# A change to a kernel

A Trainium2 kernel in raw Bass. Each change is traced through the code before it is run; then its result is given, and at the end why.

## The inputs

From the reference program:

~~~python
D_MODEL = 2048
BATCH = 1
SEQ = 256
DEPTH = 1
Q_BLOCK = 128
HEAD_WIDTH = 128
MLA_HEADS = (D_MODEL // 2) // HEAD_WIDTH
MLA_NOPE_DIM = 128
MLA_ROPE_DIM = 64
MLA_V_DIM = 128
MLA_QK_DIM = MLA_NOPE_DIM + MLA_ROPE_DIM
MLA_Q_RANK = 768
MLA_KV_RANK = 512
MLA_WIDTH = MLA_HEADS * MLA_V_DIM
FOX_HEADS = (D_MODEL // 2) // HEAD_WIDTH
FOX_HEAD_DIM = HEAD_WIDTH
FOX_WIDTH = FOX_HEADS * FOX_HEAD_DIM
D_MIX = MLA_WIDTH + FOX_WIDTH
ROPE_THETA = 10000.0
NORM_EPS = 1e-6
IN_SPLITS = (MLA_Q_RANK, MLA_KV_RANK, MLA_ROPE_DIM, MLA_WIDTH,
             FOX_WIDTH, FOX_WIDTH, FOX_WIDTH, FOX_HEADS, FOX_WIDTH)
D_IN = (MLA_Q_RANK + MLA_KV_RANK + MLA_ROPE_DIM + MLA_WIDTH
        + 4 * FOX_WIDTH + FOX_HEADS)
HEAD_DIM = 128
HEADS_PER_GROUP = 4
DILATED_GROUPS = ((128, 1), (512, 4), (2048, 16))
N_ATT_GROUPS = 3
N_ATT_HEADS = N_ATT_GROUPS * HEADS_PER_GROUP
ATT_WIDTH = N_ATT_HEADS * HEAD_DIM
ATT_OUT_WIDTH = HEADS_PER_GROUP * HEAD_DIM
ROPE_DIM = HEAD_DIM // 4
def setup_inputs(seed=0):
    out = dict(first_inputs(seed))
    for name, value in second_inputs(seed + 1).items():
        if name != "x":
            out[name + "_2"] = value
    return out
def setup_inputs(seed=0):
    import zlib
    import numpy as np
    out = dict(_drawn_inputs(seed))
    spreads = {}
    factors = {'g_q_latent': 8.0,
     'g_kv_latent': 5.775,
     'g_post': 3.767,
     'ffn1_norm_2': 3.575,
     'mix_norm_2': 2.919,
     'sg_ln_g_2': 6.772,
     'sg_ln_b_2': 30.933,
     'sg_b_2': 4.781,
     'ffn2_norm_2': 4.054,
     'b_forget': 57.032}
    for name, (base, spread) in spreads.items():
        noise = np.random.default_rng([zlib.crc32(name.encode()), seed]).standard_normal(out[name].shape)
        drawn = base * np.exp(spread * noise) if base else spread * noise
        out[name] = __import__('jax').numpy.asarray(drawn.astype(out[name].dtype))
    for name, factor in factors.items():
        out[name] = (out[name] * factor).astype(out[name].dtype)
    return out
~~~

## The kernel

This version passes the check below. Parts that the changes do not touch are left out, as marked.

~~~python
import math
from contextlib import ExitStack
import concourse.bass as bass
from concourse import mybir
F32 = mybir.dt.float32
F32R = mybir.dt.float32r
I32 = mybir.dt.int32
ACT = mybir.ActivationFunctionType
ALU = mybir.AluOpType
AX = mybir.AxisListType
P = 128
D = 2048
SEQ = 256
HALVES = SEQ // P
W = 512
KD = D // P
# ... lines 17 to 47 left out
TILES = 2
RING = 4
AHEAD = 3
G_D = KD // TILES
GAINS = {"pre": 0, "lat": 16, "ffn1": 26, "mix": 42, "ffn2": 58, "sg_b": 74}
GAIN_ROWS = 86
NORMS = ("pre", "q", "kv", "post", "ffn1", "mix", "ln", "ffn2", "final")
# ... lines 55 to 78 left out
X_OPENED, POST_OPENED = 0, 4
# ... lines 80 to 87 left out
def raw_target(group):
    n = 16 * (group // RING + 1)
    if group >= LAT2_FIRST:
        n += 16 * ((min(group, LAT2_END - RING + group % RING) - LAT2_FIRST) // RING + 1)
    return n
class Place:
    def __init__(self):
        self.n = dict(group=0, unit=0, job=0, chunk=0, ready=0, score=0, value=0, turn=0)
# ... lines 96 to 111 left out
def build(nc, x, positions, w_in, w_uq, w_ukv, b_forget, w_out, g_post, ffn1_w_gate_2, ffn1_w_up_2,
# ... lines 113 to 115 left out
    with ctx:
# ... lines 117 to 123 left out
        act_hi, top = place_at("act_hi", [P, KD, SEQ], F32R, top)
        act_lo, top = place_at("act_lo", [P, KD, SEQ], F32R, top)
        raw, top = place_at("raw", [P, RING, TILES, W], F32, top)
# ... lines 127 to 235 left out
        raw_in = [sem(f"raw_in{i}") for i in range(RING)]
# ... lines 237 to 243 left out
        x_half = [sem(f"x_half{h}") for h in range(HALVES)]
# ... lines 245 to 247 left out
        post_part, second_chunk = sem("post_part"), sem("second_chunk")
# ... lines 249 to 275 left out
        after_mix_in = after_ffn1 + 15 * G_D
        after_mixer = after_mix_in + CHUNKS * (2 * G_D + 8) + CHUNKS * G_D
        @block.sync
        def _(sp):
            at = Place()
            def load(w, k, col, width=W, extra=None):
                slot = at.n["group"] % RING
                if at.n["group"] >= RING:
                    sp.wait_ge(lo_ready, at.target("group", 1 - RING))
                rows = w[k * TILES * P:(k + 1) * TILES * P, :].rearrange("(t p) n -> p t n", p=P)
                main = width - (HEADS if extra is not None else 0)
                cols = slice(col, col + main) if isinstance(col, int) else bass.ds(col, main)
                sp.dma_start(raw[:, slot, :, 0:main], rows[:, :, cols]).then_inc(raw_in[slot], 16)
                if extra is not None:
                    sp.dma_start(raw[:, slot, :, main:width],
                                 rows[:, :, extra:extra + HEADS]).then_inc(raw_in[slot], 16)
                at.n["group"] += 1
            def unit(w, groups, col, width=W, extra=None):
                for k in range(groups):
                    load(w, k, col, width, extra)
                at.n["unit"] += 1
            def ffn(w_gate, w_up, w_down):
                for i in at.loop(sp, FF_CHUNKS, dict(group=2 * G_D, unit=2)):
                    unit(w_gate, G_D, i * W)
                    unit(w_up, G_D, i * W)
                for c in range(CHUNKS):
                    unit(w_down, KF // TILES, c * W)
# ... lines 303 to 309 stand in the diff
                    sp.dma_start(xres[:, :, k * W:(k + 1) * W],
                                 x[:, k * W:(k + 1) * W].rearrange("(h p) n -> p h n", p=P)).then_inc(x_in[k], 16)
            unit(w_in, G_D, W)
            unit(w_in, G_D, 2 * W, LAT2, extra=C_FL)
            for c in range(3):
                unit(w_uq, QR // P // TILES, c * W)
            for c in range(4):
                unit(w_ukv, KVR // P // TILES, c * W)
            for c in range(6):
                unit(w_in, G_D, C_FQ + c * W)
            for c in range(2):
                unit(w_in, G_D, C_GM + c * W)
            for c in range(2):
                unit(w_in, G_D, C_GF + c * W)
            for c in range(CHUNKS):
                unit(w_out, G_D, c * W)
            ffn(ffn1_w_gate_2, ffn1_w_up_2, ffn1_w_down_2)
            unit(w_in_2, G_D, 0)
            for i in at.loop(sp, 4, dict(group=2 * G_D, unit=2)):
                unit(w_in_2, G_D, i * (2 * W) + W)
                unit(w_in_2, G_D, i * (2 * W) + 2 * W)
            for c in range(3):
                unit(w_in_2, G_D, W2_VS + c * W)
            for c in range(3):
                unit(w_in_2, G_D, W2_U + c * W)
            def merge_chunk(col):
                unit(w_in_2, G_D, col + W2_GA)
# ... lines 337 to 340 left out
            for i in at.loop(sp, CHUNKS - 1, dict(group=2 * G_D + 8, unit=4)):
# ... lines 342 to 345 left out
            assert at.n["group"] == ALL_GROUPS
# ... lines 347 to 355 left out
        def _(pool):
# ... lines 357 to 378 left out
            for part in range(2):
                pool.dma_start(nc_rows[part][:], nc_dram[part * (HEADS // 2):(part + 1) * (HEADS // 2), :]
# ... lines 381 to 423 left out
        def _(pe):
            at = Place()
            def groups(count, hi, lo, width=W, opening_from=None, between=None, ends_by_half=0):
                if at.n["unit"] >= 2:
                    pe.wait_ge(acc_free[at.n["unit"] % 2], at.target("unit", 0, 2, 2))
                if at.n["chunk"] and opening_from is None:
                    pe.wait_ge(chunk_split, at.target("chunk"))
                pair = acc[at.n["unit"] % 2]
                first_group = at.n["group"]
                def product(left, right, j, t, half):
                    return nc.tensor.matmul(
                        pair[:, half, 0:width], left[:, j * TILES + t, half * P:(half + 1) * P],
                        right[:, (first_group + j) % RING, t, 0:width],
                        start=right is whi and left is hi and (j, t) == (0, 0),
                        stop=right is wlo and (j, t) == (count - 1, TILES - 1), skip_group_check=True)
                def half_group(j, half):
                    ahead = first_group + j + 1 - at.n["group"]
                    pe.wait_ge(hi_ready, at.target("group", ahead))
                    if opening_from is not None:
                        pe.wait_ge(half_hi, opening_from + TILES * half + j + 1)
                    for t in range(TILES):
                        product(hi, whi, j, t, half)
                    if opening_from is not None:
                        pe.wait_ge(half_lo, opening_from + TILES * half + j + 1)
                    for t in range(TILES):
                        product(lo, whi, j, t, half)
                    pe.wait_ge(lo_ready, at.target("group", ahead))
                    for t in range(TILES):
# ... lines 452 to 461 stand in the diff
                for j in range(opens, count - ends_by_half):
                    pe.wait_ge(hi_ready, at.target("group", 1))
                    for t in range(TILES):
                        for half in range(HALVES):
                            product(hi, whi, j, t, half)
                    for t in range(TILES):
                        for half in range(HALVES):
                            product(lo, whi, j, t, half)
                    pe.wait_ge(lo_ready, at.target("group", 1))
                    for t in range(TILES):
                        for half in range(HALVES):
                            last = product(hi, wlo, j, t, half)
                    last.then_inc(group_used, 1)
                    at.n["group"] += 1
                    yield j
                for j in range(count - ends_by_half, count):
                    last = half_group(j, 0)
                if ends_by_half:
                    last.then_inc(half_used, 1)
                for j in range(count - ends_by_half, count):
                    half_group(j, 1).then_inc(group_used, 1)
                    at.n["group"] += 1
                    yield j
                at.n["unit"] += 1
            def job(blocks):
                bank = at.n["job"] % 2
# ... lines 488 to 493 left out
            def transpose_chunk(src, col=0, tiles=4, from_input=None):
                if from_input is None:
                    pe.wait_ge(chunk_ready, at.target("ready", 1))
                    at.n["ready"] += 1
# ... lines 498 to 503 left out
                at.n["chunk"] += 1
            def transpose_part(half, part):
                job([(P, slice(t * P, (t + 1) * P), xres[:, half, (TILES * part + t) * P:(TILES * part + t + 1) * P])
                     for t in range(TILES)])
            def h_turns():
                at.n["chunk"] += 1
            def exchanged(chunks=1):
                at.n["ready"] += chunks
                at.n["chunk"] += chunks
# ... lines 513 to 523 left out
            def chunk_is_split():
                pe.wait_ge(chunk_split, at.target("chunk"))
# ... lines 526 to 528 left out
            def keep_warm(count):
                for _ in range(count):
                    nc.tensor.matmul(s_ps[:, 0:P], ones[:], ones[:], start=True, stop=True, skip_group_check=True)
            def opened(j):
                if j == 1:
                    pe.wait_ge(chunk_split, at.n["chunk"] - 1)
                elif j % 2 == 0:
                    later = min(j + 1, CHUNKS) - (j * TILES // 4 + 1)
                    pe.wait_ge(chunk_split, at.n["chunk"] - later)
# ... lines 538 to 583 left out
                    values([(pt1, kv[:, :, h * 2 * P + P:(h + 1) * 2 * P])])
            def fox_step(step, h):
                if step == "scores":
                    landed(EX_FOX + 3)
                    copied(5)
                    scores(lambda tok, keys: [(head_rows(fox_rows[h // 4], h % 4, tok),
                                               head_keys(fox_back[2 + h // 4], h % 4, keys))])
                elif step == "probs":
                    pe.wait_ge(probs_ready, HEADS + h + 1)
                    probs(s1)
                else:
                    values([(pt1, fox[:, :, 2 * FOX + h * P:2 * FOX + (h + 1) * P])])
            def mix_step(step, h, g):
                if step == "scores":
                    landed(EX_MIX + 5)
                    copied(8)
                    scores(lambda tok, keys: [(head_rows(mix_rows[g], h, tok),
                                               head_keys(mix_back[GROUPS_M + g], h, keys))])
                elif step == "probs":
                    if g == 0:
                        pe.wait_ge(probs_ready, 2 * HEADS + h + 1)
                    probs(s2[:, g, :])
                else:
                    values([(pt2[:, i, :], v2[:, :, (i * PER_GROUP + h) * P:(i * PER_GROUP + h + 1) * P])
                            for i in range(GROUPS_M)])
            pe.wait_ge(ones_ready, 1)
            keep_warm(9)
# ... lines 611 to 626 stand in the diff
            for j in groups(G_D, act_hi, act_lo):
                if j == 3:
                    transpose_chunk(lat, 0)
            for j in groups(G_D, act_hi, act_lo, LAT2):
                if j == 3:
                    transpose_chunk(lat, W)
            for c in range(3):
                for j in groups(QR // P // TILES, lat_hi, lat_lo):
                    if (c, j) == (0, 0):
                        transpose_chunk(lat, 2 * W, 2)
            for c in range(4):
                for j in groups(KVR // P // TILES, lat_hi[:, 6:10, :], lat_lo[:, 6:10, :]):
                    pass
            def attention_at(n):
                if n == 2:
                    pe.wait_ge(rope_ready, 3)
                    job([(ROPE, slice(half * P, half * P + P), lat[:, half, QR + KVR:QR + KVR + ROPE])
                         for half in range(HALVES)]
                        + [(P, slice(SEQ + half * P, SEQ + half * P + P), lat[:, half, QR + KVR - ROPE:QR + KVR + ROPE])
                           for half in range(HALVES)])
                for where, step, h in MLA_STEPS:
                    if where == n:
                        mla_step(step, h)
                if n == 42:
                    pe.wait_ge(forget_v, 3)
                    pe.wait_ge(fix_in, 16)
# ... lines 653 to 668 left out
            for c in range(6):
                for j in groups(G_D, act_hi, act_lo):
                    if n == 0:
                        for u in (8, 9):
                            pe.wait_ge(acc_free[u % 2], 2 * (u // 2 + 1))
                    attention_at(n)
                    n += 1
            for c in range(4):
                for j in groups(G_D, act_hi, act_lo):
                    if (c, j) == (0, 0):
                        for u in (14, 15):
                            pe.wait_ge(acc_free[u % 2], 2 * (u // 2 + 1))
                    attention_at(n)
                    n += 1
                    if (c, j) == (3, 7):
                        exchanged(CHUNKS - 2)
            for c in range(CHUNKS):
                for j in groups(G_D, o_hi, o_lo, ends_by_half=4 if c == CHUNKS - 1 else 0):
                    if c == CHUNKS - 1 and j == 5:
                        pe.wait_ge(post_part, 1)
                        for part in range(2):
                            transpose_part(0, part)
                    if c == 0 and j == 0:
                        attention_at(n)
                    if c == 0 and j == 3:
                        exchanged()
                        chunk_is_split()
                        transpose_chunk(o_sb, 3 * W)
                    if c == 0 and j == 5:
# ... lines 698 to 711 stand in the diff
                        if j in (0, 2, 4):
                            opening(j // 2 + 1)
                        if j in (1, 3, 5):
                            pe.wait_ge(chunk_split, chunks_split + (j + 1) // 2 + 1)
                    if not first_one and j == 3:
                        exchanged()
                        chunk_is_split()
                        transpose_chunk(xres, 3 * W)
                    if not first_one and j == 5:
                        chunk_is_split()
                for j in groups(G_D, act_hi, act_lo):
                    pass
                for i in at.loop(pe, FF_CHUNKS - 1, dict(group=2 * G_D, unit=2, chunk=1)):
                    for j in groups(G_D, act_hi, act_lo):
                        if j == 3:
                            h_turns()
                    for j in groups(G_D, act_hi, act_lo):
                        pass
                for c in range(CHUNKS):
                    for j in groups(KF // TILES, h_hi, h_lo, ends_by_half=4 if not first_one and c == CHUNKS - 1 else 0):
                        if j == 3:
                            if c == 0:
                                h_turns()
                            elif first_one:
                                exchanged()
                        if c == 0 and j == KF // TILES - 3:
                            chunk_is_split()
            ffn(True)
            for j in groups(G_D, act_hi, act_lo):
# ... lines 741 to 744 left out
            for i in at.loop(pe, 4, dict(group=2 * G_D, unit=2)):
                for c in range(2):
                    for j in groups(G_D, act_hi, act_lo):
                        pass
            n = -2 * G_D
            for c in range(6):
                for j in groups(G_D, act_hi, act_lo):
# ... lines 752 to 771 left out
            def merge_chunk(first_one):
                for j in groups(G_D, act_hi, act_lo):
# ... lines 774 to 780 left out
                for j in groups(G_D, act_hi, act_lo):
# ... lines 782 to 786 left out
            for i in at.loop(pe, CHUNKS - 1, dict(group=2 * G_D + 8, unit=4, chunk=1, ready=1)):
# ... lines 788 to 799 left out
        def _(act):
            at = Place()
            at.n["ready"] = -CHUNKS
            copies = [0]
            def split_hi(n):
                m = at.n["group"] + n
                if at.turn is None and m >= ALL_GROUPS:
                    return
                width = LAT2 if LAT2_FIRST <= m < LAT2_END else W
                slot = m % RING
                target = raw_target(m)
                if at.turn is not None:
                    target = target + at.turn * (16 * at.adds["group"] // RING)
                act.wait_ge(raw_in[slot], target)
                if m >= RING:
                    act.wait_ge(group_used, at.target("group", n + 1 - RING))
                nc.scalar.activation(whi[:, slot, :, 0:width], raw[:, slot, :, 0:width],
                                     ACT.Copy).then_inc(hi_ready, 1)
            def groups(count, last_split=True):
                for j in range(count):
                    if last_split or j < count - 1:
                        split_hi(AHEAD)
                    at.n["group"] += 1
                    yield j
                at.n["unit"] += 1
            def unit_ready():
                act.wait_ge(group_used, at.target("group"))
            def pair():
                return acc[at.n["unit"] % 2], acc_free[at.n["unit"] % 2]
            def chunk_hi(hi, tile, gain=None, tiles=4):
# ... lines 830 to 844 left out
                at.n["chunk"] += 1
                at.n["ready"] += 1
            def part_hi(half, part, gain):
                bank = at.n["job"] % 2
                act.wait_ge(tr_done, at.n["job"] + 1)
                for t in range(TILES):
                    k = TILES * part + t
                    last = nc.scalar.activation(act_hi[:, k, half * P:(half + 1) * P], tr[bank][:, t * P:(t + 1) * P],
                                                ACT.Copy, scale=gains[:, gain + k:gain + k + 1])
                last.then_inc(half_hi, 1)
                at.n["job"] += 1
                if (half, part) == (1, 1):
                    at.n["chunk"] += 1
                    at.n["ready"] += 1
# ... lines 859 to 868 left out
            def turned_hi(hi, tile, back, gain=None):
# ... lines 870 to 884 left out
                at.n["chunk"] += 1
            def opening(j, gain):
                if j < CHUNKS:
                    chunk_hi(act_hi, 4 * j, gain + 4 * j)
# ... lines 889 to 903 left out
            def scaled(norm, half):
                n = NORMS.index(norm)
                return rs[:, n, half:half + 1]
            def copy_out(dest, cols, norm, width=W):
                unit_ready()
                a, free = pair()
                nc.scalar.activation(dest[:, 0, cols], a[:, 0, 0:width], ACT.Copy,
                                     scale=scaled(norm, 0)).then_inc(free, 1)
            def activate(dest, func, norm):
                unit_ready()
                a, free = pair()
                for half in range(HALVES):
                    last = nc.scalar.activation(dest[:, half, :], a[:, half, :], func, scale=scaled(norm, half))
                    last.then_inc(free, 1)
            def norm_ready(norm):
                act.wait_ge(rs_ready, NORMS.index(norm) + 1)
            def job_out(dest, src_cols, rows=P):
                bank = at.n["job"] % 2
                act.wait_ge(tr_done, at.n["job"] + 1)
                nc.scalar.activation(dest, tr[bank][0:rows, src_cols], ACT.Copy).then_inc(tr_free[bank], 1)
                at.n["job"] += 1
            def softmax(src_of, scale):
                at.n["value"] += 1
                act.wait_ge(max_ready, at.n["value"])
                for qb in range(2):
                    last = nc.scalar.activation(src_of[qb], src_of[qb], ACT.Exp, bias=soft[:, 1, qb:qb + 1],
# ... lines 930 to 944 stand in the diff
            for j in groups(G_D):
                if j == 0:
                    opening(3, GAINS["pre"])
                if j == 1:
                    act.dma_start(fix[:, P:544], fixed[:, P:544]).then_inc(fix_in, 16)
                if j == 2:
                    act.dma_start(pos_i[:], positions.rearrange("a (h p) -> p (a h)", p=P),
                                  allow_slow_non_contiguous=True).then_inc(pos_in, 16)
                if j == 6:
                    take_root("pre")
            at.n["unit"] -= 1
            norm_ready("pre")
            copy_out(lat, slice(0, W), "pre")
            at.n["unit"] += 1
            for j in groups(G_D):
                if j == 3:
                    chunk_hi(lat_hi, 0, GAINS["lat"])
                if j == 4:
                    act.wait_ge(angle_ready, 1)
                    nc.scalar.activation(angle[:, 2:4], angle[:, 2:4], ACT.Sin).then_inc(trig_ready, 1)
                if j == 7:
                    copy_out(lat, slice(W, 2 * W), "pre")
            for j in groups(G_D):
                if j == 1:
                    take_root("q")
                if j == 3:
                    chunk_hi(lat_hi, 4, GAINS["lat"] + 4)
                if j == 7:
                    copy_out(lat, slice(2 * W, LAT), "pre", LAT2)
            for c in range(3):
                for j in groups(QR // P // TILES):
                    if (c, j) == (0, 0):
                        chunk_hi(lat_hi, 8, GAINS["lat"] + 8, 2)
# ... lines 978 to 1014 left out
            for c in range(6):
                for j in groups(G_D):
                    attention_at(n)
                    n += 1
                    if j == 7:
                        act.wait_ge(turn_left, 16 * min(5, 2 * (c // 2 + 1)))
                        copy_out(fox, slice(c * W, (c + 1) * W), "pre")
            for c in range(4):
                for j in groups(G_D):
# ... lines 1024 to 1027 left out
                    if c and j == 7:
                        turned_hi(o_hi, 4 * (c - 1), o_back)
                        at.n["ready"] += 1
                    if j == 7:
                        if c:
                            act.wait_ge(chunk_ready, at.n["ready"])
                        unit_ready()
                        a, free = pair()
                        for half in range(HALVES):
                            nc.scalar.activation(gate_tmp[:, half, :], a[:, half, :], ACT.Silu,
                                                 scale=scaled("pre", half)).then_inc(free, 1)
            for c in range(CHUNKS):
                for j in groups(G_D, last_split=c < CHUNKS - 1):
# ... lines 1041 to 1044 left out
                    if c == CHUNKS - 1:
# ... lines 1046 to 1050 left out
                        if j == 6:
                            for part in range(2):
                                part_hi(0, part, GAINS["ffn1"])
# ... lines 1054 to 1056 left out
            split_hi(AHEAD - 1)
            def ffn(norm, first_one):
                gain = GAINS[norm]
                for j in groups(G_D):
                    if first_one and j == 0:
                        for part in range(2):
                            part_hi(1, part, gain)
                    if first_one and j in (0, 2, 4):
                        opening(j // 2 + 1, gain)
                    if not first_one and j == 3:
                        chunk_hi(act_hi, 12, gain + 12)
# ... lines 1068 to 1075 left out
                for i in at.loop(act, FF_CHUNKS - 1, dict(group=2 * G_D, unit=2, chunk=1, turn=1)):
# ... lines 1077 to 1083 left out
                next_gain = GAINS["mix"]
                for c in range(CHUNKS):
                    for j in groups(KF // TILES):
                        if c == 0 and j == 5:
                            turned_hi(h_hi, KF - 4, h_back[:])
                        if j == 8 and c and first_one:
                            turned_hi(act_hi, 4 * (c - 1), h_back[:], next_gain + 4 * (c - 1))
                            at.n["ready"] += 1
# ... lines 1092 to 1094 left out
            for j in groups(G_D):
                if j == 3:
                    chunk_hi(act_hi, 12, GAINS["mix"] + 12)
# ... lines 1098 to 1105 left out
            for i in at.loop(act, 2, dict(group=2 * G_D, unit=2)):
# ... lines 1107 to 1133 left out
            def merge_chunk(first_one, i=None):
                for j in groups(G_D):
                    if first_one:
                        if 1 <= j <= 6:
                            at.n["job"] += 1
                        if j == 5:
                            at.n["turn"] = EX_ATT
                            turned_hi(att_hi, 0, back_s[:])
                            at.n["ready"] += 1
                    elif j == 7:
                        turned_hi(merged_hi, i * 4, back_s[:])
                        at.n["ready"] += 1
# ... lines 1146 to 1149 left out
                for j in groups(G_D):
                    if first_one and j in (0, 3, 6):
                        turned_hi(sg_hi, 4 * (j // 3), u_back[j // 3])
                        at.n["ready"] += 1
# ... lines 1154 to 1158 left out
            for i in at.loop(act, CHUNKS - 1, dict(group=2 * G_D + 8, unit=4, chunk=1, ready=1, turn=1)):
                merge_chunk(False, i)
            for c in range(CHUNKS):
                for j in groups(G_D):
                    if j == 3 and c == 0:
                        chunk_hi(merged_hi, 12)
                    if j == 7 and c:
                        turned_hi(act_hi, 4 * (c - 1), back_s[:], GAINS["ffn2"] + 4 * (c - 1))
                        at.n["ready"] += 1
# ... lines 1168 to 1180 left out
        def _(dve):
# ... lines 1182 to 1187 left out
            def split_lo(n):
                m = at.n["group"] + n
                if at.turn is None and m >= ALL_GROUPS:
                    return
                width = LAT2 if LAT2_FIRST <= m < LAT2_END else W
                slot = m % RING
                dve.wait_ge(hi_ready, at.target("group", n + 1))
                nc.vector.tensor_tensor(wlo[:, slot, :, 0:width], raw[:, slot, :, 0:width],
                                        whi[:, slot, :, 0:width].bitcast(F32), ALU.subtract).then_inc(lo_ready, 1)
            def groups(count, last_split=True):
                for j in range(count):
                    if last_split or j < count - 1:
                        split_lo(AHEAD)
                    at.n["group"] += 1
                    yield j
                at.n["unit"] += 1
            def unit_ready():
                dve.wait_ge(group_used, at.target("group"))
            def pair():
                return acc[at.n["unit"] % 2], acc_free[at.n["unit"] % 2]
            def chunk_lo(hi, lo, tile, gain=None, tiles=4):
# ... lines 1209 to 1228 left out
                at.n["chunk"] += 1
                at.n["ready"] += 1
            def part_lo(half, part, gain, opening_from):
                bank = at.n["job"] % 2
                dve.wait_ge(half_hi, opening_from + TILES * half + part + 1)
                tok = slice(half * P, (half + 1) * P)
                for t in range(TILES):
                    k = TILES * part + t
                    last = nc.vector.scalar_tensor_tensor(
                        act_lo[:, k, tok], tr[bank][:, t * P:(t + 1) * P], gains[:, gain + k:gain + k + 1],
                        act_hi[:, k, tok].bitcast(F32), ALU.mult, ALU.subtract)
                last.then_inc(half_lo, 1)
                dve.wait_ge(half_lo, opening_from + TILES * half + part + 1)
                dve.sem_inc(tr_free[bank], 1)
                at.n["job"] += 1
                if (half, part) == (1, 1):
                    dve.sem_inc(chunk_split, 1)
                    at.n["chunk"] += 1
                    at.n["ready"] += 1
            at.n["chunk_job"], at.n["ready"] = 0, -CHUNKS
            def turned_lo(hi, lo, tile, back, gain=None):
# ... lines 1250 to 1274 left out
                at.n["chunk"] += 1
# ... lines 1276 to 1282 left out
            def opening(j, gain):
                if j < CHUNKS:
                    chunk_lo(act_hi, act_lo, 4 * j, gain + 4 * j)
            def row_stats(dest, chunk, src, half):
                return nc.vector.bn_stats(dest[:, half, chunk, :], src)
# ... lines 1288 to 1373 left out
                for qb, b in enumerate(blocks):
                    last = nc.vector.tensor_reduce(soft[:, 0, qb:qb + 1], b, axis, ALU.max)
                settled(last)
                nc.vector.tensor_scalar(soft[:, 1, :], soft[:, 0, :], -scale, None, ALU.mult).then_inc(max_ready, 1)
            def values_out(dest, col):
                at.n["value"] += 1
                dve.wait_ge(probs_ready, at.n["value"])
                settled(nc.vector.reciprocal(soft[:, 3, :], soft[:, 2, :]))
                dve.wait_ge(values_done, at.n["value"])
                for qb in range(HALVES):
                    last = nc.vector.tensor_scalar(dest[:, qb, col:col + P], o_ps[:, qb * P:(qb + 1) * P],
                                                   soft[:, 3, qb:qb + 1], None, ALU.mult)
                last.then_inc(values_used, 1)
            def add_residual(c, factor):
                unit_ready()
                a, free = pair()
                cols = slice(c * W, (c + 1) * W)
                nc.vector.scalar_tensor_tensor(xres[:, :, cols], a[:], factor, xres[:, :, cols],
                                               ALU.mult, ALU.add).then_inc(free, 2)
                dve.wait_ge(free, at.target("unit", 0, 2, 2) + 2)
                for half in range(HALVES):
                    last = row_stats(stats, c, xres[:, half, cols], half)
                last.then_inc(chunk_ready, 1)
            def add_last_residual(c, factor, half):
                cols = slice(c * W, (c + 1) * W)
                nc.vector.scalar_tensor_tensor(xres[:, half, cols], acc[at.n["unit"] % 2][:, half, :], factor,
# ... lines 1400 to 1411 stand in the diff
            def residual_stats(pair_of_chunks):
                for c in (2 * pair_of_chunks, 2 * pair_of_chunks + 1):
                    for half in range(HALVES):
                        last = row_stats(stats, c, xres[:, half, c * W:(c + 1) * W], half)
                settled(last)
            for j in groups(G_D):
                if j == 0:
                    opening(3, GAINS["pre"])
                if j in (4, 5):
                    for c in (2 * j - 8, 2 * j - 7):
                        if c == 0:
                            for half in range(HALVES):
                                dve.wait_ge(x_half[half], 16)
                        else:
                            dve.wait_ge(x_in[c], 16)
                    residual_stats(j - 4)
                if j == 6:
                    mean_square("pre", stats, 4, EPS_RMS)
                    row_scale("pre")
                if j == 7:
                    norm_ready("pre")
                    copy_out(lat, slice(0, W), "pre")
                    dve.wait_ge(acc_free[0], 2)
                    dve.sem_inc(chunk_ready, 1)
            sin, cos = angle[:, 2], angle[:, 3]
            for j in groups(G_D):
# ... lines 1438 to 1447 left out
                if j == 1:
                    for part in two_pi_parts():
                        settled(nc.vector.scalar_tensor_tensor(angle[:, 0], angle[:, 1], -part, angle[:, 0],
# ... lines 1451 to 1459 left out
                if j == 3:
                    chunk_lo(lat_hi, lat_lo, 0, GAINS["lat"])
                if j == 7:
                    copy_out(lat, slice(W, 2 * W), "pre")
                    dve.wait_ge(acc_free[1], 2)
                    dve.sem_inc(chunk_ready, 1)
            for j in groups(G_D):
# ... lines 1467 to 1474 left out
                if j == 3:
                    chunk_lo(lat_hi, lat_lo, 4, GAINS["lat"] + 4)
                if j == 7:
                    copy_out(lat, slice(2 * W, LAT), "pre", LAT2)
                    dve.wait_ge(acc_free[0], 4)
                    dve.sem_inc(chunk_ready, 1)
            for c in range(3):
                for j in groups(QR // P // TILES):
                    if (c, j) == (0, 0):
                        chunk_lo(lat_hi, lat_lo, 8, GAINS["lat"] + 8, 2)
# ... lines 1485 to 1593 left out
            for c in range(6):
                for j in groups(G_D):
# ... lines 1596 to 1601 left out
                    if j == 7:
                        dve.wait_ge(turn_left, 16 * min(5, 2 * (c // 2 + 1)))
                        copy_out(fox, slice(c * W, (c + 1) * W), "pre")
# ... lines 1605 to 1608 left out
            for c in range(4):
                for j in groups(G_D):
# ... lines 1611 to 1614 left out
                    if c and j == 7:
                        turned_lo(o_hi, o_lo, 4 * (c - 1), o_back)
                        at.n["ready"] += 1
                    if j == 7 and c < 3:
                        gate_chunk(c)
                        dve.wait_ge(chunk_ready, at.n["ready"] + 1)
# ... lines 1621 to 1629 left out
            for c in range(CHUNKS):
                for j in groups(G_D, last_split=c < CHUNKS - 1):
# ... lines 1632 to 1646 left out
                    if c == CHUNKS - 1:
                        if j == 1:
                            first_chunks("post", stats2)
                        if j == 4:
# ... lines 1651 to 1653 left out
                            post_half(0, 0).then_inc(post_part, 1)
                            post_gain(c, 0)
                        if j == 6:
                            for part in range(2):
                                part_lo(0, part, GAINS["ffn1"], POST_OPENED)
# ... lines 1659 to 1661 left out
            post_half(0, 1).then_inc(post_part, 1)
            post_half(1, 1).then_inc(second_chunk, 1)
            dve.wait_ge(post_part, 2)
# ... lines 1665 to 1676 left out
            def ffn(norm, first_one):
                gain = GAINS[norm]
                if first_one:
                    for part in range(2):
                        part_lo(1, part, gain, POST_OPENED)
                    split_lo(AHEAD - 1)
                for j in groups(G_D):
# ... lines 1684 to 1691 left out
                    if first_one and j in (5, 6):
                        if j == 5:
                            dve.wait_ge(chunk_ready, at.n["ready"])
                        residual_stats(j - 5)
                    if not first_one and j == 3:
                        chunk_lo(act_hi, act_lo, 12, gain + 12)
# ... lines 1698 to 1717 left out
                for i in at.loop(dve, FF_CHUNKS - 1, dict(group=2 * G_D, unit=2, chunk=1, chunk_job=2, turn=1)):
# ... lines 1719 to 1724 left out
                next_gain = GAINS["mix"]
                for c in range(CHUNKS):
                    for j in groups(KF // TILES):
# ... lines 1728 to 1731 left out
                        if j == 8 and c and first_one:
                            turned_lo(act_hi, act_lo, 4 * (c - 1), h_back[:], next_gain + 4 * (c - 1))
                            at.n["ready"] += 1
                        if j == KF // TILES - 1:
# ... lines 1736 to 1738 left out
                            else:
# ... lines 1740 to 1742 left out
                                if not first_one:
                                    if c == 0:
                                        dve.wait_ge(gfinal_in, 16)
                                    dve.wait_ge(chunk_ready, at.n["ready"] + c + 1)
# ... lines 1747 to 1764 left out
            for j in groups(G_D):
                if j == 3:
                    chunk_lo(act_hi, act_lo, 12, GAINS["mix"] + 12)
# ... lines 1768 to 1828 left out
            def spatial(b):
# ... lines 1830 to 1834 left out
                for i in range(2):
                    g = 2 * b + i
                    cols = slice(g * P, (g + 1) * P)
                    last = nc.vector.scalar_tensor_tensor(
                        u2[:, :, cols], tr[bank][:, i * SEQ:(i + 1) * SEQ].rearrange("p (c d) -> p c d", c=2),
                        gains[:, GAINS["sg_b"] + g:GAINS["sg_b"] + g + 1], u2[:, :, cols], ALU.add, ALU.mult)
# ... lines 1841 to 1848 left out
            def merge_chunk(first_one, i=None, last=False):
                for j in groups(G_D):
                    if first_one:
                        if j == 5:
                            at.n["turn"] = EX_ATT
                            turned_lo(att_hi, att_lo, 0, back_s[:])
                            at.n["ready"] += 1
                        if 1 <= j <= 6:
                            spatial(j - 1)
                    elif j == 7:
                        turned_lo(merged_hi, merged_lo, i * 4, back_s[:])
                        at.n["ready"] += 1
# ... lines 1861 to 1866 left out
                for j in groups(G_D):
                    if first_one and j in (0, 3, 6):
                        turned_lo(sg_hi, sg_lo, 4 * (j // 3), u_back[j // 3])
                        at.n["ready"] += 1
                for j in groups(6):
                    if j == 5:
# ... lines 1873 to 1879 left out
                        if not last:
                            dve.wait_ge(chunk_ready, at.target("ready", 1))
                            turn_chunk(turned_s[:], mixed)
            merge_chunk(True)
            for i in at.loop(dve, CHUNKS - 2, dict(group=2 * G_D + 8, unit=4, chunk=1, chunk_job=2, ready=1, turn=1)):
                merge_chunk(False, i)
            merge_chunk(False, CHUNKS - 2, last=True)
            for c in range(CHUNKS):
                for j in groups(G_D):
                    if j == 3 and c == 0:
                        chunk_lo(merged_hi, merged_lo, 12)
                    if j == 7 and c:
                        turned_lo(act_hi, act_lo, 4 * (c - 1), back_s[:], GAINS["ffn2"] + 4 * (c - 1))
                        at.n["ready"] += 1
# ... lines 1894 to 1918 left out
_INS = ["x", "positions", "w_in", "w_uq", "w_ukv", "b_forget", "w_out", "g_post", "ffn1_w_gate_2", "ffn1_w_up_2",
        "ffn1_w_down_2", "w_in_2", "sg_ln_g_2", "sg_ln_b_2", "sg_w_2", "w_att_out_2", "w_sg_out_2", "w_out_2",
        "ffn2_w_gate_2", "ffn2_w_up_2", "ffn2_w_down_2", "final_norm_2"]
_DROP = {"x", "w_in", "w_uq", "w_ukv", "w_out", "ffn1_w_gate_2", "ffn1_w_up_2", "ffn1_w_down_2", "w_in_2", "sg_w_2",
# ... lines 1923 to 1936 left out
        before = (s >= t) if d == 1 else ((t - s) % d == 0)
# ... lines 1938 to 1966 left out
~~~

## The check

Each version is built for the chip and then run in the instruction-level simulator with its race detector on. The run must end, and the outputs must be finite and agree with the reference within bounds. A version can fail by a data race, a semaphore race, a deadlock, NaN or inf, wrong values, a read of memory that it has not written, or a refusal by the build. The simulator fills memory that was never written with NaN and refuses most reads of bytes that still belong to an earlier tile.

## Change 1, to the kernel above

~~~diff
--- before.py
+++ after.py
@@ -303,7 +303,8 @@
             sp.dma_start(fix[:, 0:P], fixed[:, 0:P]).then_inc(ident_in, 16)
             for half in range(HALVES):
                 sp.dma_start(xres[:, half, 0:W], x[half * P:(half + 1) * P, 0:W]).then_inc(x_half[half], 16)
-            at.n["group"] += 1
+                if half == 0:
+                    load(w_in, 0, 0)
             for k in range(1, G_D):
                 load(w_in, k, 0)
                 if k < CHUNKS:
@@ -452,10 +453,13 @@
                         last = product(hi, wlo, j, t, half)
                     return last
                 opens = 0 if opening_from is None else 2
+                if opens and between:
+                    for j in range(opens):
+                        half_group(j, 0)
+                    between()
                 for j in range(opens):
-                    half_group(j, 0)
-                    between(j)
-                for j in range(opens):
+                    if not between:
+                        half_group(j, 0)
                     half_group(j, 1).then_inc(group_used, 1)
                     at.n["group"] += 1
                     yield j
@@ -611,16 +615,13 @@
             pe.wait_ge(ident_in, 16)
             pe.wait_ge(rows_in, 16)
             job([(P, slice(0, GAIN_ROWS), gain_rows[:, :])])
-            pe.wait_ge(x_half[0], 16)
-            for part in range(2):
-                transpose_part(0, part)
-            keep_warm(7)
-            def x_second_half(part):
-                pe.wait_ge(x_half[1], 16)
-                transpose_part(1, part)
-                if part == 1:
-                    at.n["chunk"] += 1
-            for j in groups(G_D, act_hi, act_lo, opening_from=X_OPENED, between=x_second_half):
+            for half in range(HALVES):
+                pe.wait_ge(x_half[half], 16)
+                for part in range(2):
+                    transpose_part(half, part)
+                keep_warm((8, 0)[half])
+            at.n["chunk"] += 1
+            for j in groups(G_D, act_hi, act_lo, opening_from=X_OPENED):
                 if j + 1 < G_D:
                     opening(j + 1, from_input=True)
                     opened(j + 1)
@@ -698,14 +699,13 @@
                         chunk_is_split()
             def ffn(first_one):
                 chunks_split = at.n["chunk"]
-                def second_half(done):
-                    if done == 1:
-                        pe.wait_ge(post_part, 2)
-                        for part in range(2):
-                            transpose_part(1, part)
-                        at.n["chunk"] += 1
-                        at.n["ready"] += 1
-                        keep_warm(5)
+                def second_half():
+                    pe.wait_ge(post_part, 2)
+                    for part in range(2):
+                        transpose_part(1, part)
+                    at.n["chunk"] += 1
+                    at.n["ready"] += 1
+                    keep_warm(5)
                 for j in groups(G_D, act_hi, act_lo, opening_from=POST_OPENED if first_one else None,
                                 between=second_half):
                     if first_one:
@@ -930,15 +930,14 @@
                                                 scale=scale, accum_out=soft[:, 2, qb:qb + 1])
                 last.then_inc(probs_ready, 1)
             act.dma_start(gain_rows[:], gains_by_row).then_inc(rows_in, 16)
-            act.dma_start(raw[:, 0], w_in[0:TILES * P, 0:W].rearrange("(t p) n -> p t n", p=P)).then_inc(raw_in[0], 16)
             job_out(gains[:], slice(0, GAIN_ROWS))
             act.wait_ge(tr_free[0], 1)
-            part_hi(0, 0, GAINS["pre"])
+            for part in range(2):
+                part_hi(0, part, GAINS["pre"])
             split_hi(0)
-            part_hi(0, 1, GAINS["pre"])
-            split_hi(1)
             for part in range(2):
                 part_hi(1, part, GAINS["pre"])
+            split_hi(1)
             opening(1, GAINS["pre"])
             split_hi(2)
             opening(2, GAINS["pre"])
@@ -1400,12 +1399,12 @@
                                                xres[:, half, cols], ALU.mult, ALU.add).then_inc(last_added, 1)
             at.n["job"] += 1
             dve.wait_ge(tr_free[0], 1)
-            part_lo(0, 0, GAINS["pre"], X_OPENED)
+            for part in range(2):
+                part_lo(0, part, GAINS["pre"], X_OPENED)
             split_lo(0)
-            part_lo(0, 1, GAINS["pre"], X_OPENED)
-            split_lo(1)
             for part in range(2):
                 part_lo(1, part, GAINS["pre"], X_OPENED)
+            split_lo(1)
             opening(1, GAINS["pre"])
             split_lo(2)
             opening(2, GAINS["pre"])
~~~

### Trace

1. The hunks in the diff's order.
 - SP: the bare `at.n["group"] += 1` becomes `load(w_in, 0, 0)`, run once at `half == 0`. It touches `raw` slot 0 and `raw_in[0]`.
 - PE `groups`: with `between`, both first halves run, then `between()` once. Without it, `half_group(j, 0)` sits beside `half_group(j, 1)`. It touches `acc`, `hi_ready`, `lo_ready`, `half_hi`, `half_lo` and `group_used`.
 - PE prologue: four part transposes (banks `tr[0]`, `tr[1]`) before the first product, `keep_warm(8)` into `s_ps`, and `chunk` counted before `groups`.
 - PE `second_half`: no argument.
 - ACT: loses its DMA into `raw[:, 0]`; `part_hi` and `split_hi` are reordered.
 - DVE: `part_lo` and `split_lo` are reordered in the same way.

2. SP load. At `half == 0`, `at.n["group"]` is 0, so slot = 0 and the branch `at.n["group"] >= RING` is not taken. `rows` is `w_in[0:256, :]`, the columns are `0:512`, and the destination is `raw[:, 0, :, 0:512]`. These are the same bytes that the removed ACT DMA wrote, with 16 added to `raw_in[0]`. The group count becomes 1, and `load(w_in, 1, 0)` uses slot 1. The total is unchanged, so `assert at.n["group"] == ALL_GROUPS` keeps its value. Is the load run twice? `if half == 0` allows one.

3. Can two increments meet one wait on `raw_in[0]`? `raw_target(0)` is 16. The next DMA on that semaphore is group 4, issued after `sp.wait_ge(lo_ready, at.target("group", 1 - RING))`, which is 1. `lo_ready` reaches 1 through `split_lo(0)`, which waits `hi_ready` ≥ 1, set by `split_hi(0)` after its wait on `raw_in[0]` ≥ 16. The second 16 thus cannot start before the first has been met, and this also protects the bytes of raw slot 0 from overwrite before `split_lo(0)` has read them. DMA completion is not FIFO per queue, by the Trainium skill's page on DMA, but `x_half[0]`, `raw_in[0]` and `x_half[1]` are three separate semaphores, so reordering among them does no harm.

4. Can SP block the prologue? Loads 1 to 3 and `x_in[1..3]` are issued before group 4's wait, as `if k < CHUNKS` follows each load. Both `x_half` DMAs come earlier. Nothing in the opening needs group 4 before `lo_ready` 1.

5. Job numbering. PE: job 0 is the gains, jobs 1 and 2 are half 0, jobs 3 and 4 are half 1. ACT: `job_out` takes job 0, then `part_hi` (0,0), (0,1), (1,0), (1,1) take 1 to 4. DVE skips 0 with `at.n["job"] += 1` and takes `part_lo` in the same order. The banks are job % 2 on all three, so each reader addresses the bank that PE filled. The body of `job` is left out; the visible releases are `tr_free[bank]` from `job_out` and from `part_lo`.

6. Does PE stall for ever at jobs 3 and 4, now before any product? Job 3 needs bank 1 back from job 1. ACT `part_hi(0, 0)` waits `tr_done` ≥ 2, which job 1 supplies, and raises `half_hi` to 1. DVE `part_lo(0, 0)` waits `half_hi` ≥ 1, raises `half_lo` to 1, waits for it and frees bank 1. Job 4 needs bank 0 from job 2, freed by `part_lo(0, 1)`. On DVE and ACT both parts of half 0 now precede group 0's split, so neither release needs a product or a weight. ACT then runs `split_hi(0)`, which needs only the load of step 2, and afterwards `part_hi(1, 0)` with `tr_done` ≥ 4. No cycle appears.

7. First products, j = 0. In `half_group(0, 0)`, ahead = 1, so the wait is `hi_ready` ≥ 1; `half_hi` ≥ 1; `half_lo` ≥ 1; `lo_ready` ≥ 1. In `half_group(0, 1)`, `half_hi` and `half_lo` ≥ 0 + 2 + 0 + 1 = 3, which is `part_hi(1, 0)` and `part_lo(1, 0)`. `left[:, j * TILES + t]` names tiles 0 and 1, the tiles `part` 0 wrote. All producers lie in front of anything on ACT or DVE that needs PE products.

8. After the yield of j = 0, PE runs `opening(1)` and `opened(1)`. `chunk` was set to 1 before `groups`. The body of `opening` is left out, but `transpose_chunk` adds 1, making 2, so the wait is `chunk_split` ≥ 1, raised in `part_lo(1, 1)`. Formerly `between` had also counted the chunk before the first yield, so the number agrees. Does counting early trigger a new wait at the start of `groups`? `if at.n["chunk"] and opening_from is None` is false because `opening_from=X_OPENED` is 0, not None.

9. j = 1. `half_group(1, 0)` now follows `opening(1)`. With group = 1, ahead = 0 + 1 + 1 - 1 = 1 and the wait is `hi_ready` ≥ 2; `half_hi` ≥ 2. `half_group(1, 1)` waits `half_hi` ≥ 4. `split_hi(1)` stands on ACT before its `opening(1)`, and `split_lo(1)` on DVE likewise. Does PE's `opening(1)` wait on something behind them? Its transposes need the banks of jobs 3 and 4, released by `part_lo(1, 0)` and `part_lo(1, 1)`, which precede `split_lo(1)`. ACT's `opening(1)` needs PE's transposes, which come before PE's j = 1 products. Both directions are satisfied.

10. Middle and last trips. After j = 1, `opened(2)` has later = 3 - 2 = 1, with chunk 3, so `chunk_split` ≥ 2, raised by DVE's `opening(1)`. Then j = 2 waits `hi_ready` ≥ 3, from `split_hi(2)` in front of ACT's `opening(2)`. The loop from `range(opens, count - ends_by_half)` is unchanged, and group 7 ends with `group_used` 8. For m = 4, `split_hi` waits `group_used` ≥ 1, given after `half_group(0, 1)`; PE's later order contains no return to slot 0 for group 0, since half 0 comes before half 1.

11. Accumulation in PSUM. `pair[:, half, 0:512]` is 512 fp32, one 2 KiB bank per half. `start` is true only for hi × whi at (j, t) = (0, 0), once per half, first in that bank. The Trainium skill's PSUM page says that `first_mm` clears the bank × quadrants, so the interleaving of the two halves, in two banks, clears nothing of the other. `stop` has no effect there. The transposes at the yields go to `tr`, and `keep_warm` to `s_ps`.

12. Is `act_hi` read while part of it is written? Half 0 products read columns 0:128 of tiles, and `part_hi(1, ...)` writes columns 128:256. `half_hi` counts in the order (0,0), (0,1), (1,0), (1,1), with the increment on the last activation of a strict FIFO engine. The waits name exactly these counts.

13. The feed-forward opening. With `opening_from=POST_OPENED` = 4, opens = 2: `half_group(0, 0)` and `half_group(1, 0)` run with ahead 1 and 2, then `between()`, and the second halves follow without a repeated first half because of `if not between`. The former `second_half(0)` did nothing, so the emitted stream is the same. For `first_one` False, `opens` is 0 and `between` is not called, again as before. A lost first half would give wrong sums; that does not happen. `post_part` ≥ 2, `chunk` and `ready` stay as they were.

14. `keep_warm((8, 0)[half])`: eight matmuls after half 0, none after half 1. They write `s_ps` with `start=True` from `ones`, already waited on by `ones_ready`. No reader of `s_ps` exists this early in the printed lines, and later score matmuls on PE follow in order.

15. Weighing. Every moved access keeps a wait whose value names its producer. The riskiest is the new SP write of `raw` slot 0 sharing `raw_in[0]` with group 4, closed by `sp.wait_ge(lo_ready, at.target("group", 1 - RING))`. Next is PE demanding all four transposes first, closed by both `part_hi` and both `part_lo` of half 0 preceding the split. The forecast is that the version passes, with the unseen bodies of `job` and `opening` as the remaining doubt.

Verdict before the run: it passes the check (chance of passing: 94 in 100).

### Result

The version passed the check. It also gave the right result on a Trainium2 chip.

## Why change 1 passed

A near version read memory that it had not written, or went out of bounds:

~~~text
RuntimeError: Attempt to read data for sbuf tensor ones_76 (id: 33) accessed memory that's potentially conflicting with
  - att_o_108 (line 122, 
~~~

From that version to this one:

~~~diff
--- before.py
+++ after.py
@@ -454,5 +454,5 @@
                     return last
                 opens = 0 if opening_from is None else 2
-                if between:
+                if opens and between:
                     for j in range(opens):
                         half_group(j, 0)
~~~

The change moves `between()` out of a loop that runs `opens` times, so that loop no longer limits the call. `ffn` passes `between=second_half` in both of its calls, while `opening_from` is `POST_OPENED` only `if first_one`. In `ffn(False)` the second gives None and `opens` is 0. Formerly `for j in range(opens)` made no trips, so `between(j)` was never reached; now `if opens and between:` does that work.

The near version has `if between:`. A function is truthy, so `second_half` runs again in the second feed-forward: `post_part` is already at 2, two transpose jobs are added, `chunk` and `ready` each move by one, and `keep_warm(5)` reads `ones`. The message names `ones_76` in memory potentially conflicting with `att_o_108`, so by then that space likely belongs to the attention output; the read through `keep_warm` is the likely one, as the message does not name the instruction. The rule, from the message and the check's description, is that most reads of bytes now held by another tensor are refused.

The reordered opening holds too: both `part_hi(0, part, GAINS["pre"])` and both `part_lo` of half 0 precede `split_hi(0)` and `split_lo(0)`, so both `tr` banks come free for half 1.

The trace in hindsight. The forecast was right. Step 13 decided it: "`opens` is 0 and `between` is not called" is the guard whose loss broke the near version, although the step names wrong sums as the risk and not the stale `ones`. Step 6 closes the other large risk, the bank releases. Steps 5, 6 and 8 lean on the omitted bodies of `job` and PE's `opening`, and step 11 on the undeclared layout of `acc`; the passing runs, in the simulator and on a chip, settle those doubts for this version. Step 15 ranks the raw slot 0 write first and leaves the guard of step 13 out of its summary.

To carry over. When a callback moves out of a loop that may make zero trips, check every call that passes it with a zero count, and check whether the bytes of the buffers it reads are held by another tensor at that point.
